# A change to a kernel

A Trainium2 kernel in raw Bass. Each change is traced through the code before it is run; then its result is given, and at the end why.

## The inputs

From the reference program:

~~~python
D_MODEL = 1024
BATCH = 1
SEQ = 512
DEPTH = 1
HEAD_DIM = 64
MIX_WIDTH = D_MODEL
ATTN_WIDTH = MIX_WIDTH // 2
ATTN_Q_HEADS = ATTN_WIDTH // HEAD_DIM
ATTN_KV_HEADS = 2
KV_WIDTH = ATTN_KV_HEADS * HEAD_DIM
WINDOW = 128
ATTN_BLOCK = 128
RWKV_WIDTH = MIX_WIDTH // 4
RWKV_HEADS = RWKV_WIDTH // HEAD_DIM
DECAY_LORA = 64
ICLR_LORA = 64
RWKV_LN_EPS = 64e-5
GLA_VAL_WIDTH = MIX_WIDTH // 4
GLA_HEADS = 4
GLA_VAL_DIM = GLA_VAL_WIDTH // GLA_HEADS
GLA_KEY_WIDTH = GLA_VAL_WIDTH // 2
GLA_KEY_DIM = GLA_KEY_WIDTH // GLA_HEADS
GLA_GATE_LORA = 16
GLA_GATE_NORMALIZER = 16.0
GLA_CHUNK = 64
IN_SPLITS = (ATTN_WIDTH, KV_WIDTH, KV_WIDTH, ATTN_WIDTH,
             3 * RWKV_WIDTH, RWKV_WIDTH,
             GLA_KEY_WIDTH, GLA_KEY_WIDTH, GLA_VAL_WIDTH, GLA_VAL_WIDTH)
IN_WIDTH = 2 * ATTN_WIDTH + 2 * KV_WIDTH + 4 * RWKV_WIDTH + 2 * GLA_KEY_WIDTH + 2 * GLA_VAL_WIDTH
NORM_EPS = 1e-6
DEPTH_2 = 2
N_META = 16
BLOCK_Q = 128
ROPE_THETA = 10000.0
RMS_EPS = 1e-6
def setup_inputs(seed=0):
    out = dict(first_inputs(seed))
    for name, value in second_inputs(seed + 1).items():
        if name != "x":
            out[name + "_2"] = value
    return out
def setup_inputs(seed=0):
    import zlib
    import numpy as np
    out = dict(_drawn_inputs(seed))
    spreads = {}
    factors = {'attn_sinks': 4.357,
     'rwkv_mu_w': 8.0,
     'rwkv_a0': 4.001,
     'rwkv_k_k': 5.165,
     'rwkv_k_a': 2.887,
     'rwkv_ln_w': 3.394,
     'rwkv_ln_b': 4.687,
     'gla_gk_b': 3.448,
     'gla_norm_w': 3.373,
     'da_lambda_q1_2': 8.0,
     'da_subln_2': 3.265,
     'dsa_norm_2': 4.327,
     'dsa_idx_k_norm_2': 5.623,
     'ffn_norm_2': 2.877,
     'ffn_conv_b_2': 2.923}
    for name, (base, spread) in spreads.items():
        noise = np.random.default_rng([zlib.crc32(name.encode()), seed]).standard_normal(out[name].shape)
        drawn = base * np.exp(spread * noise) if base else spread * noise
        out[name] = __import__('jax').numpy.asarray(drawn.astype(out[name].dtype))
    for name, factor in factors.items():
        out[name] = (out[name] * factor).astype(out[name].dtype)
    return out
~~~

## The kernel

This version passes the check below. Parts that the changes do not touch are left out, as marked.

~~~python
import math
from contextlib import ExitStack
import numpy as np
from concourse import mybir
P = 128
D = 1024
KT = D // P
T1 = 512
META = 16
T2 = T1 + META
HALF = T2 // 2
FFN = 2816
FT = FFN // P
RING = 8
RAW = 4
SPLIT = 2
# ... lines 17 to 33 left out
N_OUT = 8
N_DA = 24
N_DSA = 31
N_UP = 2 * FT
N_DOWN = 3 * KT
S_IN1 = N_ADA
S_OUT1 = S_IN1 + N_IN1
S_DA = S_OUT1 + N_OUT
S_DAO = S_DA + N_DA
S_UP0 = S_DAO + N_OUT
S_DOWN0 = S_UP0 + N_UP
S_DSA = S_DOWN0 + N_DOWN
S_DSAO = S_DSA + N_DSA
S_UP1 = S_DSAO + N_OUT
S_DOWN1 = S_UP1 + N_UP
N_SLOTS = S_DOWN1 + N_DOWN
def build(nc, ins, out_t):
# ... lines 51 to 57 left out
    def sb(name, shape, dt=F32):
        return ctx.enter_context(nc.sbuf_tensor(name, shape, dt))
    def sem(name):
        return ctx.enter_context(nc.semaphore(name))
    class Steps:
        def __init__(self, eng, counter):
            self.eng, self.counter, self.n = eng, counter, 0
        def did(self, ins):
            ins.then_inc(self.counter, 1)
            self.n += 1
            return ins
        def settle(self):
            self.eng.wait_ge(self.counter, self.n)
        def link(self, ins):
            self.did(ins)
            self.settle()
    psum = ctx.enter_context(nc.psum_tensor("banks", [P, 8, 512], F32))
# ... lines 75 to 77 left out
    ones = sb("ones", [P, P])
    identb = sb("identb", [P, P], BF16)
    causalb = sb("causalb", [P, P], BF16)
    rs = sb("rs", [P, T2])
    ada = sb("ada", [P, 24])
    small = sb("small", [P, 64])
    stat = sb("stat", [P, 4, 8])
    stat2 = sb("stat2", [P, 8])
# ... lines 86 to 110 left out
    def col(name, i=0, n=1):
        a = COL[name][0] + i
        return cols[:, a:a + n]
# ... lines 114 to 191 left out
    ARENA2 = 29376
    raw = sb("raw", [P, RAW, KT * P])
    w_hi = sb("w_hi", [P, SPLIT, KT * P], F32R)
    w_lo = sb("w_lo", [P, SPLIT, KT * P], F32R)
    hn_hi = sb("hn_hi", [P, KT, T2], F32R)
    hn_lo = sb("hn_lo", [P, KT, T2], F32R)
    sq = sb("sq", [P, 2, T2])
# ... lines 199 to 201 left out
    cosT = cb.take(T2)
    sinT = cb.take(T2)
    kz = cb.take(8, T2)
    rope_buf = cb.take(2, 4, T2)
    oT = rope_buf.rearrange("p a b t -> p (a b) t")
    vch = cb.take(2, T2)
    wch = vch[:, 0, :]
# ... lines 209 to 213 left out
    assert cb.at <= ARENA2 - 8 * 2 * T2 - 5 * 1024
    cb.at = ARENA2 - 8 * 2 * T2 - 5 * 1024
    vtok = cb.take(5, 1024)
# ... lines 217 to 222 stand in the diff
    a_lo = third.enter_context(nc.sbuf_tensor("a_lo", [P, FT, T2], F32R))
    u_in = third.enter_context(nc.sbuf_tensor("u_in", [P, 4, T2 + 2], F32))
    u_c = third.enter_context(nc.sbuf_tensor("u_c", [P, 4, T2], F32))
    third.close()
    def rope_t(i, j):
        return rope_buf[:, i % 2, j, :]
    def prob(u, c, maps=2):
        return prob_buf[:, u % 4, c, :] if maps == 2 else prob_flat[:, u % 4, :]
    def prob1(j):
        return prob_flat[:, j, :]
    w_loaded = [sem(f"w_loaded{r}") for r in range(RING)]
    raw_loaded = [sem(f"raw_loaded{r}") for r in range(RAW)]
    names = """slot_used params_in x_in consts_in meta_in out_stored dve_step act_step pool_step
# ... lines 236 to 238 left out
        g_absz g_ln g_cum g_diff g_exp g_lvl g_score g_taken g_zero g_tr g_trc g_qk g_sc g_sd g_ops g_ost g_osq g_osum g_ovar g_ostd g_done
        r_zero r_kkraw r_kksq r_kksum r_kkstd r_decay r_exps r_ready r_bon r_bonsum r_prod r_masked r_tokps r_toksb
# ... lines 241 to 248 stand in the diff
    block = ctx.enter_context(nc.Block())
    def bank(b, n=T1):
        return psum[:, b, 0:n]
    def pair(g, parts=P):
        return psum[0:parts, 2 * (g % 3):2 * (g % 3) + 2, 0:HALF]
    def halves(v):
        return v.rearrange("p (a b) -> p a b", a=2)
# ... lines 256 to 264 left out
    def y1(g):
        return y1_buf[:, g, :]
# ... lines 267 to 269 left out
    EPS = 1e-6
# ... lines 271 to 284 left out
        return banks_of(2 * (n % 3) + c if n < 4 else 2 + 2 * c, n)
    def sc_sb(v, n):
# ... lines 287 to 296 stand in the diff
                t = slice(a * HALF, (a + 1) * HALF)
                o = psum[:, 2 * (g % 3) + a, 0:HALF]
                mm(o, w[0][:, j, :], x[0][:, k, t], start=first, stop=False)
# ... lines 300 to 321 stand in the diff
            pe.wait_ge(S["v_ch"], base + j + 1)
            if j >= 1:
                pe.wait_ge(S["v_tok"], base + j)
# ... lines 325 to 327 left out
            last.then_inc(S["v_tr"], 1)
        def attention(maps, heads, base_u, base_sc):
# ... lines 330 to 369 left out
            def values(u):
                hd, n, w = units[u]
                pe.wait_ge(S["a_pt"], base_u + u + 1)
                if u >= 1:
                    pe.wait_ge(S["a_o"], base_u + u)
                e = (hd * maps // 2) * P
                for j in range(n + 1):
                    kj = TILES[j][1]
                    last = mm(psum[:, 7, 0:w], vtok[0:kj, j, e:e + P], pt[0:kj, u % 2, j * w:(j + 1) * w], start=j == 0, stop=j == n)
                last.then_inc(S["a_pv"], 1)
# ... lines 380 to 388 left out
        def residual(s0, base, first_free):
            for g in range(KT):
                w = slot(s0 + g)
                if g >= 3:
                    pe.wait_ge(S["res_done"], base + g - 2)
                else:
                    first_free(g)
# ... lines 396 to 406 stand in the diff
                if g >= 3:
                    pe.wait_ge(S["res_done"], base + g - 2)
                else:
                    pe.wait_ge(S["u_evac"], N_UP * (i + 1))
                for part in range(3):
                    w = slot(n)
                    for k in range(8 * part, min(8 * part + 8, FT)):
                        if g == 0:
                            pe.wait_ge(S["a_ready"], FT * i + k + 1)
# ... lines 416 to 426 stand in the diff
                pe.wait_ge(S["v_ch"], g - 16 + 1)
        def da_after(g):
# ... lines 429 to 436 left out
        for hd in range(8):
            pe.wait_ge(S["hd_sq"], hd + 1)
            if hd >= 3:
                pe.wait_ge(S["hd_var"], hd - 2)
            for a in range(2):
                last = mm(psum[:, 2 * (hd % 3) + a, 0:HALF], ones[:, :], prob(hd, 1)[:, a * HALF:(a + 1) * HALF], start=True, stop=True)
            last.then_inc(S["hd_sum"], 1)
# ... lines 444 to 453 stand in the diff
                pe.wait_ge(S["ki_normed"], 1)
            elif g == 6:
                pe.wait_ge(S["wi_ch"], 1)
# ... lines 457 to 475 left out
        for i, (n, hd) in enumerate([(n, hd) for n in range(1, 5) for hd in range(8)]):
# ... lines 477 to 482 left out
            else:
                for a in range(2):
                    last = mm(psum[0:16, 2 * (i % 3) + a, 0:HALF], q, ki2[:, a * HALF:(a + 1) * HALF], start=True, stop=True)
# ... lines 486 to 492 stand in the diff
                v_transpose(g - 24, 8)
        project(S_DSA, range(7, N_DSA), 4, dsa_free2, dsa_after)
        v_transpose(7, 8)
        for b in range(2):
            pe.wait_ge(scattered[b], 128 * 9)
        pe.wait_ge(S["v_tok"], 16)
        attention(1, 16, 40, 80)
# ... lines 500 to 590 stand in the diff
                m = 4 * p + r
# ... lines 592 to 604 stand in the diff
                hd, n, w = units[u]
                act.wait_ge(S["a_max"], base_u + u + 1)
# ... lines 607 to 613 left out
            def copy_pt(u):
# ... lines 615 to 620 left out
                else:
                    A(pt[:, u % 2, 0:64], psum[:, 6, 0:64], ACT.Copy)
                    A(pt[0:16, u % 2, 64:80], psum[0:16, 6, 64:80], ACT.Copy).then_inc(S["a_pt"], 1)
            def out(u):
                hd, n, w = units[u]
                act.wait_ge(S["a_pv"], base_u + u + 1)
                r = slice(0, P) if maps == 2 else slice(64 * (hd % 2), 64 * (hd % 2) + 64)
# ... lines 628 to 634 stand in the diff
                if u + LA_ACT < len(units):
                    exps(u + LA_ACT)
                copy_pt(u)
# ... lines 638 to 691 stand in the diff
            A(prob(hd, 1), oT[:, hd, :], ACT.Square).then_inc(S["hd_sq"], 1)
            if hd:
                act.wait_ge(S["hd_var"], hd)
                A(prob(hd - 1, 0), prob(hd - 1, 0), ACT.Sqrt).then_inc(S["hd_std"], 1)
            if hd >= 2:
                head_high(hd - 2)
        act.wait_ge(S["hd_var"], 8)
# ... lines 699 to 713 stand in the diff
        ahead(S_DSA + 4)
        ahead(S_DSA + 5)
# ... lines 716 to 723 stand in the diff
        for i, (n, hd) in enumerate([(n, hd) for n in range(1, 5) for hd in range(8)]):
# ... lines 725 to 727 left out
            A(sc_sb(prob1(i % 2), n), idx_bank(i, n), ACT.Relu, scale=0.125).then_inc(S["i_relu"], 1)
        act.wait_ge(S["qz_zero"], 3)
        for i in range(10, 18):
            ahead(S_DSA + 7 + 2 * (i - 10))
            if i > 10:
# ... lines 733 to 765 stand in the diff
            a, b = pair(g), pair(g + 1)
            V.tensor_tensor(halves(rope_t(i, 0)), a, cos2, ALU.mult)
# ... lines 768 to 781 stand in the diff
                hd, n, w = units[u]
# ... lines 783 to 796 left out
            def normalise(u):
# ... lines 798 to 802 left out
                if maps == 2:
                    st.did(V.tensor_scalar(s[:, 7:8], s[:, 7:8], nlam[0:w], None, ALU.mult))
                    st.link(V.tensor_scalar(p0, p0, s[:, 6:7], None, ALU.mult))
                    V.scalar_tensor_tensor(out=p0, in0=prob(u, 1)[0:w, 0:keys(n)], scalar=s[:, 7:8], in1=p0, op0=ALU.mult, op1=ALU.add).then_inc(S["a_prob"], 1)
# ... lines 807 to 810 left out
            for u in range(len(units)):
# ... lines 812 to 828 stand in the diff
                st.link(V.tensor_scalar(c, u[:, 2:T2 + 2], w[2], col("conv_b", n), ALU.mult, ALU.add))
                st.link(V.scalar_tensor_tensor(out=c, in0=u[:, 1:T2 + 1], scalar=w[1], in1=c, op0=ALU.mult, op1=ALU.add))
                V.scalar_tensor_tensor(out=c, in0=u[:, 0:T2], scalar=w[0], in1=c, op0=ALU.mult, op1=ALU.add).then_inc(S["conv_done"], 1)
                if g % 2:
# ... lines 833 to 850 stand in the diff
            V.tensor_scalar(halves(prob(hd, 0)), pair(hd), 1.0 / P, EPS, ALU.mult, ALU.add).then_inc(S["hd_var"], 1)
            ve.wait_ge(S["hd_std"], hd + 1)
# ... lines 853 to 867 stand in the diff
        ve.wait_ge(scattered[0], 128 * 5)
        for j in range(2):
            V.scalar_tensor_tensor(out=halves(rope_t(1, 2 + j)), in0=pair(4 + j), scalar=col("idx_norm", j), in1=halves(rope_t(1, 0)),
# ... lines 871 to 887 left out
        for i, (n, hd) in enumerate([(n, hd) for n in range(1, 5) for hd in range(8)]):
# ... lines 889 to 901 left out
        def take_eight(r):
# ... lines 903 to 905 left out
            st.link(V.match_replace(out=s, in_to_replace=top8[0:w, :], in_values=s, imm_value=SELECTED))
# ... lines 907 to 920 stand in the diff
    @block.sync
    def _(sp):
        sp.dma_start(cond, ins["cond"]).then_inc(S["c_in"], 16)
        sp.dma_start(cols[:, :], ins["columns"]).then_inc(S["params_in"], 16)
        for r in range(RING):
            sp.dma_start(ring[:, r, :], ins["weights"][r]).then_inc(w_loaded[r], 16)
# ... lines 927 to 946 left out
        for n in range(S_IN1 + 10, S_DA):
            refill(n)
            j = n - S_IN1 - 16
            if 0 <= j < N_GATE:
                if j:
                    sp.wait_ge(S["gate_used"], j)
                sp.dma_start(gate_w, ins["gate_w"][j]).then_inc(S["gate_in"], 16)
# ... lines 954 to 966 stand in the diff
            sp.dma_start(out_t[:, k:k + 2, :], h[:, k:k + 2, META:T2]).then_inc(S["out_stored"], 16)
        sp.wait_ge(S["out_stored"], 16 * (KT // 2))
    @block.tensor
    def _(pe):
        mm = nc.tensor.matmul
# ... lines 972 to 1055 left out
        for lv in range(8):
            if lv < 7:
                pe.wait_ge(S["g_lvl"], lv + 1)
            if lv == 0:
# ... lines 1060 to 1072 stand in the diff
            last.then_inc(S["g_tr"], 1)
        pe.wait_ge(S["g_qk"], 1)
# ... lines 1075 to 1176 left out
        st = Steps(pool, S["pool_step"])
# ... lines 1178 to 1187 left out
    def _(act):
        A = nc.scalar.activation
        st = Steps(act, S["act_step"])
# ... lines 1191 to 1225 left out
        evac(gz, 12, ACT.Identity, bias=col("gk_b")).then_inc(done, 1)
        take(13)
        evac(gq, 13, scale=32.0 ** -0.5).then_inc(done, 1)
# ... lines 1229 to 1298 left out
        for i in range(2):
# ... lines 1300 to 1317 left out
            for c in range(8):
# ... lines 1319 to 1324 left out
                A(sg[:, i, c * 64:(c + 1) * 64], psum[:, 4 + c % 2, 0:64], ACT.Copy).then_inc(S["r_ysb"], 1)
            act.wait_ge(S["r_cent"], i + 1)
            A(r_e[:, 0, :], sg[:, i, :], ACT.Square).then_inc(S["r_ysq"], 1)
            act.wait_ge(S["r_yvar"], i + 1)
            A(r_e[:, 1, :], r_e[:, 1, :], ACT.Sqrt).then_inc(S["r_ystd"], 1)
        for g in range(N_OUT):
# ... lines 1331 to 1336 stand in the diff
    @block.vector
    def _(ve):
        V = nc.vector
        st = Steps(ve, S["dve_step"])
        V.memset(ones[:, :], 1.0).then_inc(S["zero_cols"], 1)
# ... lines 1342 to 1351 left out
        V.tensor_scalar(rs[:, 0:T1], bank(1), 1.0 / D, 1e-6, ALU.mult, ALU.add).then_inc(S["norm_var"], 1)
# ... lines 1353 to 1360 left out
        st.link(V.scalar_tensor_tensor(out=small[:, 8:16], in0=ada[:, 8:16], scalar=1.0, in1=col("norm_pre", 0, 8), op0=ALU.add, op1=ALU.mult))
# ... lines 1362 to 1366 left out
            V.tensor_scalar(h1[:, k, 1:T1 + 1], h1[:, k, 1:T1 + 1], ada[:, k:k + 1], None, ALU.add).then_inc(S["hn_ready"], 1)
# ... lines 1368 to 1380 left out
        V.scalar_tensor_tensor(out=norm_tmp[:, 0:T1], in0=gz, scalar=-1.0, in1=gz, op0=ALU.mult, op1=ALU.min).then_inc(S["g_absz"], 1)
# ... lines 1382 to 1395 left out
        st.link(V.scalar_tensor_tensor(out=gz, in0=gz, scalar=0.0, in1=norm_tmp[:, 0:T1], op0=ALU.min, op1=ALU.subtract))
# ... lines 1397 to 1488 left out
        for i in range(2):
# ... lines 1490 to 1557 left out
            V.scalar_tensor_tensor(out=sg[:, i, :], in0=bank(0), scalar=-1.0 / 64, in1=sg[:, i, :], op0=ALU.mult, op1=ALU.add).then_inc(S["r_cent"], 1)
            ve.wait_ge(S["r_ysum"], i + 1)
            V.tensor_scalar(r_e[:, 1, :], bank(1), 1.0 / 64, 64e-5, ALU.mult, ALU.add).then_inc(S["r_yvar"], 1)
            ve.wait_ge(S["r_ystd"], i + 1)
            st.link(V.reciprocal(r_e[:, 1, :], r_e[:, 1, :]))
# ... lines 1563 to 1577 stand in the diff
    k, m = w.shape
# ... lines 1579 to 1593 left out
def _layout(a):
# ... lines 1595 to 1597 left out
    cut = np.cumsum([512, 128, 128, 512, 768, 256, 128, 128, 256, 256])
# ... lines 1599 to 1625 left out
    weights = np.concatenate(streams, axis=0)
# ... lines 1627 to 1636 left out
    parts = {
# ... lines 1638 to 1659 left out
def _constants():
# ... lines 1661 to 1682 left out
    return {
# ... lines 1684 to 1688 left out
        "cosT": np.tile(np.cos(ang).T, (4, 1)).astype(f32), "sinT": np.tile(np.sin(ang).T, (4, 1)).astype(f32),
    }
def kernel(**inputs):
# ... lines 1692 to 1695 left out
    ins = {k[3:]: nc.dram_tensor(k, v.shape, mybir.dt.from_np(v.dtype), kind="ExternalInput").ap() for k, v in arrays.items()}
# ... lines 1697 to 1701 left out
~~~

## The check

Each version is built for the chip and then run in the instruction-level simulator with its race detector on. The run must end, and the outputs must be finite and agree with the reference within bounds. A version can fail by a data race, a semaphore race, a deadlock, NaN or inf, wrong values, a read of memory that it has not written, or a refusal by the build. The simulator fills memory that was never written with NaN and refuses most reads of bytes that still belong to an earlier tile.

## Change 1, to the kernel above

~~~diff
--- before.py
+++ after.py
@@ -217,6 +217,12 @@
     qz = cb.take(8, 2, T2)
     qiz = vtok.rearrange("p a b -> p (a b)")[:, 0:8 * T2].rearrange("p (a b t) -> p a b t", a=4, b=2)
     second.close()
+    heads_out = ExitStack()
+    heads_out.enter_context(nc.sbuf_tensor("ahead_of_o_lo", [P, 2 * T2], F32))
+    o_lo = heads_out.enter_context(nc.sbuf_tensor("o_lo", [P, KT, T2], F32R))
+    heads_out.enter_context(nc.sbuf_tensor("ahead_of_o_hi", [P, ARENA2 - 8 * 2 * T2 - 10 * T2], F32))
+    o_hi = heads_out.enter_context(nc.sbuf_tensor("o_hi", [P, KT, T2], F32R))
+    heads_out.close()
     third = ExitStack()
     third.enter_context(nc.sbuf_tensor("tables_again", [P, 2 * T2], F32))
     a_hi = third.enter_context(nc.sbuf_tensor("a_hi", [P, FT, T2], F32R))
@@ -241,8 +247,8 @@
         r_nready r_tps r_tsb r_xps r_wps r_t1sb r_wsb r_ups r_usb r_sps r_ssb r_yps r_ysb
         r_mean r_cent r_ysq r_ysum r_yvar r_ystd r_done x_upd x1_done
             rope_in qz_zero lam_prod lam_sum lam_exp rope_read rope_done v_ch v_tr v_tok a_sc a_max a_exp a_prob a_tr a_pt a_pv a_o
-            hd_sq hd_sum hd_var hd_std hd_done res_done u_zero u_evac conv_done silu_done a_ready
-            w_hi_done w_split sq_used normed x_hi o_hi o_split prod_done a_hi_done final_done
+            hd_sq hd_sum hd_var hd_std hd_done res_done u_evac conv_done silu_done a_ready
+            w_hi_done w_split_d w_split_p sq_used x_hi o_hi o_split prod_done a_hi_done final_done
             ki_sq ki_sum ki_var ki_std ki_normed ki_done wi_ch wi_tr i_sc i_relu i_acc""".split()
     scattered = [sem(f"scattered{i}") for i in range(2)]
     S = {n: sem(n) for n in names}
@@ -287,10 +293,22 @@
         return v[:, 0:keys(n)] if n < 4 else halves(v[0:16, :])
     def hn_base(v):
         return KT * (v - 1)
+    POOL_SLOTS = range(S_DSA + 7, S_DSAO + 2)
+    def split_of(n):
+        if n in POOL_SLOTS:
+            return S["w_split_p"], n - POOL_SLOTS.start + 1
+        earlier = n - S_DA + 1
+        return S["w_split_d"], earlier if n < POOL_SLOTS.start else earlier - len(POOL_SLOTS)
+    def square_sum(v):
+        return prob1(0) if v == 2 else u_c[:, 0, :]
+    def square(v, k):
+        if k == 0:
+            return square_sum(v)
+        return prob1(1 + k % 2) if v == 2 else sq[:, k % 2, :]
     def tensor_block2(pe):
         mm = nc.tensor.matmul
         def slot(n):
-            pe.wait_ge(S["w_split"], n - S_DA + 1)
+            pe.wait_ge(*split_of(n))
             return [w[:, (n - S_DA) % SPLIT, :].rearrange("p (k m) -> p k m", k=KT) for w in (w_hi, w_lo)]
         def both(g, w, x, j, k, first, last):
             for a in range(2):
@@ -300,22 +318,22 @@
                 mm(o, w[0][:, j, :], x[1][:, k, t], start=False, stop=False)
                 ins_ = mm(o, w[1][:, j, :], x[0][:, k, t], start=False, stop=last)
             return ins_
-        def sums(v):
-            for k in range(KT):
-                pe.wait_ge(S["norm_sq"], KT * v + k + 1)
-                for a in range(2):
-                    last = mm(psum[:, 6 + a, 0:HALF], ones[:, :], sq[:, k % 2, a * HALF:(a + 1) * HALF], start=k == 0, stop=k == KT - 1)
-                last.then_inc(S["sq_used"], 1)
+        def norm_sum(v):
+            pe.wait_ge(S["sq_used"], (KT - 1) * (v - 1))
+            for a in range(2):
+                last = mm(psum[:, 6 + a, 0:HALF], ones[:, :], square_sum(v)[:, a * HALF:(a + 1) * HALF], start=True, stop=True)
+            last.then_inc(S["norm_sum"], 1)
         def project(s0, groups, v, free, after=None):
             for g in groups:
                 w = slot(s0 + g)
-                if g >= 3:
-                    free(g - 3)
+                free(g)
                 for k in range(KT):
                     if g == 0:
                         pe.wait_ge(S["hn_ready"], hn_base(v) + k + 1)
                     last = both(g, w, (hn_hi, hn_lo), k, k, k == 0, k == KT - 1)
                 last.then_inc(S["slot_used"], 1)
+                if g == 0:
+                    norm_sum(v)
                 if after:
                     after(g)
         def v_transpose(j, base):
@@ -396,11 +414,16 @@
                 for k in range(KT):
                     if g == 0:
                         pe.wait_ge(S["o_split"], base // 2 + k + 1)
-                    last = both(g, w, (hn_hi, hn_lo), k, k, k == 0, k == KT - 1)
+                    last = both(g, w, (o_hi, o_lo), k, k, k == 0, k == KT - 1)
                 last.then_inc(S["slot_used"], 1)
+        def residual_read(g, base):
+            pe.wait_ge(S["res_done"], base + (7, 8, 6)[g])
         def ffn(i, v, s_up, s_down, base):
             def free(g):
-                pe.wait_ge(S["u_evac"], N_UP * i + g + 1)
+                if g < 3:
+                    residual_read(g, base - 8)
+                else:
+                    pe.wait_ge(S["u_evac"], N_UP * i + g - 2)
             project(s_up, range(N_UP), v, free)
             n = s_down
             for g in range(KT):
@@ -416,11 +439,13 @@
                         last = both(g, w, (a_hi, a_lo), k % 8, k, k == 0, k == FT - 1)
                     last.then_inc(S["slot_used"], 1)
                     n += 1
-        sums(2)
         pe.wait_ge(S["lam_prod"], 1)
         mm(psum[:, 0, 0:2], ones[:, :], stat2[:, 0:2], start=True, stop=True).then_inc(S["lam_sum"], 1)
         pe.wait_ge(S["lam_exp"], 1)
         def da_free(g):
+            g -= 3
+            if g < 0:
+                return
             if g < 16:
                 pe.wait_ge(S["rope_read"], g // 2 + 1)
             else:
@@ -444,10 +469,12 @@
         def da_o_free(g):
             pe.wait_ge(S["hd_var"], 8)
         residual(S_DAO, 0, da_o_free)
-        sums(3)
         ffn(0, 3, S_UP0, S_DOWN0, 8)
-        sums(4)
         def dsa_free(g):
+            if g < 3:
+                residual_read(g, 8)
+                return
+            g -= 3
             if g < 4:
                 pe.wait_ge(S["rope_read"], 8 + g // 2 + 1)
             elif g < 6:
@@ -486,7 +513,7 @@
             last.then_inc(S["i_sc"], 1)
         pe.wait_ge(S["i_relu"], 32)
         def dsa_free2(g):
-            if g >= 7:
+            if g >= 10:
                 dsa_free(g)
         def dsa_after(g):
             if g > 23:
@@ -500,91 +527,60 @@
         def dsa_o_free(g):
             pe.wait_ge(S["a_max"], 120)
         residual(S_DSAO, 16, dsa_o_free)
-        sums(5)
         ffn(1, 5, S_UP1, S_DOWN1, 24)
-        sums(6)
+        norm_sum(6)
     def pool_block2(pool):
         g = nc.gpsimd
         def weight_rest(n):
             pool.wait_ge(S["w_hi_done"], n - S_DA + 1)
             w = (n - S_DA) % SPLIT
-            g.tensor_tensor(w_lo[:, w, :], raw[:, (n - S_DA) % RAW, :], w_hi[:, w, :].bitcast(F32), ALU.subtract).then_inc(S["w_split"], 1)
+            g.tensor_tensor(w_lo[:, w, :], raw[:, (n - S_DA) % RAW, :], w_hi[:, w, :].bitcast(F32), ALU.subtract).then_inc(S["w_split_p"], 1)
         def output_rests(base):
             for k in range(KT):
                 pool.wait_ge(S["o_hi"], base + k + 1)
-                g.tensor_tensor(hn_lo[:, k, :], oT[:, k, :], hn_hi[:, k, :].bitcast(F32), ALU.subtract).then_inc(S["o_split"], 1)
-        def ffn(i, s_up):
-            def product_rest(m):
-                pool.wait_ge(S["a_hi_done"], FT * i + m + 1)
-                g.tensor_tensor(a_lo[:, m, :], u_c[:, (2 * m + 1) % 4, :], a_hi[:, m, :].bitcast(F32), ALU.subtract).then_inc(S["a_ready"], 1)
-            for j in range(2, N_UP + 2):
-                weight_rest(s_up + j)
-                if j >= 5 and j % 2:
-                    product_rest((j - 5) // 2)
-            product_rest(FT - 1)
-            for j in range(N_UP + 2, N_UP + N_DOWN):
-                weight_rest(s_up + j)
-        for n in range(S_DA, S_DA + 2):
-            weight_rest(n)
+                g.tensor_tensor(o_lo[:, k, :], oT[:, k, :], o_hi[:, k, :].bitcast(F32), ALU.subtract).then_inc(S["o_split"], 1)
         pool.wait_ge(S["x1_done"], KT)
         g.memset(qz, 0.0).then_inc(S["qz_zero"], 1)
-        for n in range(S_DA + 2, S_DAO + 2):
-            weight_rest(n)
         output_rests(0)
-        for n in range(S_DAO + 2, S_UP0 + 2):
-            weight_rest(n)
-        ffn(0, S_UP0)
-        for n in range(S_DSA, S_DSA + 7):
-            weight_rest(n)
-            if n in (S_DSA + 2, S_DSA + 3):
-                half = 2 * (n - S_DSA - 2)
-                for p in range(half, half + 2):
-                    z = g.memset(qiz[:, p], 0.0)
-                if half:
-                    z.then_inc(S["qz_zero"], 1)
-            elif n in (S_DSA + 4, S_DSA + 5):
-                half = 4 * (n - S_DSA - 4)
-                for p in range(half, half + 4):
-                    z = g.memset(qz[:, p], 0.0)
-                if half:
-                    z.then_inc(S["qz_zero"], 1)
-        for n in range(S_DSA + 7, S_DSAO + 2):
+        pool.wait_ge(S["norm_var"], 5)
+        g.memset(qiz, 0.0).then_inc(S["qz_zero"], 1)
+        g.memset(qz, 0.0).then_inc(S["qz_zero"], 1)
+        for n in POOL_SLOTS:
             weight_rest(n)
         output_rests(8)
-        for n in range(S_DSAO + 2, S_UP1 + 2):
-            weight_rest(n)
-        ffn(1, S_UP1)
+    def weight_high(act, n):
+        if n >= N_SLOTS:
+            return
+        act.wait_ge(S["slot_used"], max(S_DA, n - SPLIT + 1))
+        j = n - S_DA
+        act.wait_ge(raw_loaded[j % RAW], 16 * (j // RAW + 1))
+        nc.scalar.activation(w_hi[:, j % SPLIT, :], raw[:, j % RAW, :], ACT.Copy).then_inc(S["w_hi_done"], 1)
     def act_block2(act):
         A = nc.scalar.activation
         st = Steps(act, S["act_step"])
         st.n = 1
+        act.wait_ge(S["lam_sum"], 1)
+        A(stat2[:, 2:4], psum[:, 0, 0:2], ACT.Exp).then_inc(S["lam_exp"], 1)
         act.wait_ge(S["x1_done"], KT)
         act.dma_start(cosT, ins["cosT"]).then_inc(S["rope_in"], 16)
         act.dma_start(sinT, ins["sinT"]).then_inc(S["rope_in"], 16)
-        def weight_high(n):
-            if n >= N_SLOTS:
-                return
-            if n >= S_DA + SPLIT:
-                act.wait_ge(S["slot_used"], n - SPLIT + 1)
-            j = n - S_DA
-            act.wait_ge(raw_loaded[j % RAW], 16 * (j // RAW + 1))
-            A(w_hi[:, j % SPLIT, :], raw[:, j % RAW, :], ACT.Copy).then_inc(S["w_hi_done"], 1)
         def ahead(n):
-            weight_high(n + SPLIT)
-        def squares(v, ready):
-            for k in range(KT):
-                ready(k)
-                if KT * (v - 2) + k >= 2:
-                    act.wait_ge(S["sq_used"], KT * (v - 2) + k - 1)
-                if k < 2 and v > 2:
-                    act.wait_ge(S["hn_ready"], hn_base(v - 1) + KT)
-                A(sq[:, k % 2, :], h[:, k, :], ACT.Square).then_inc(S["norm_sq"], 1)
+            weight_high(act, n + SPLIT)
+        def norm_tile(v, k, gain):
+            if v < 6:
+                A(hn_hi[:, k, :], h[:, k, :], ACT.Identity, scale=gain(k)).then_inc(S["x_hi"], 1)
+            if k >= 3:
+                act.wait_ge(S["sq_used"], (KT - 1) * (v - 2) + k - 2)
+            A(square(v, k), h[:, k, :], ACT.Square).then_inc(S["norm_sq"], 1)
+        def norm_root(v):
             act.wait_ge(S["norm_var"], v + 1)
             A(rs[:, :], rs[:, :], ACT.Sqrt).then_inc(S["norm_std"], 1)
-        def norm_highs(v):
-            for k in range(KT):
-                act.wait_ge(S["normed"], KT * (v - 2) + k + 1)
-                A(hn_hi[:, k, :], sq[:, k % 2, :], ACT.Copy).then_inc(S["x_hi"], 1)
+        def residual(v, s0, parts, base, gain=None):
+            for g in range(KT):
+                for part in range(parts):
+                    ahead(s0 + parts * g + part)
+                act.wait_ge(S["res_done"], base + g + 1)
+                norm_tile(v, g, gain)
         def scatter(i, p, dst):
             act.wait_ge(S["rope_done"], i + 1)
             for r in range(4):
@@ -592,13 +588,6 @@
                 for half, src in enumerate((rope_t(i, 0), rope_t(i, 3))):
                     at = 64 * (m % 2) + 32 * half
                     act.dma_start(dst(m)[at:at + 32], src[32 * r:32 * r + 32, :]).then_inc(scattered[i % 2], 16)
-        def values(s0, g0, base):
-            for j in range(8):
-                act.wait_ge(S["slot_used"], s0 + g0 + j + 1)
-                if j >= 2:
-                    act.wait_ge(S["v_tr"], base + j - 1)
-                A(halves(vch[:, j % 2, :]), pair(g0 + j), ACT.Copy).then_inc(S["v_ch"], 1)
-                ahead(s0 + g0 + j)
         def attention(maps, heads, base_u, base_sc):
             units = [(hd, n, w) for hd in range(heads) for n, w in TILES]
             def exps(u):
@@ -628,7 +617,7 @@
                 A(oT[r, hd * maps // 2, n * P:n * P + w], psum[r, 7, 0:w], ACT.Copy).then_inc(S["a_o"], 1)
                 if maps == 1 and u % 10 == 9:
                     act.wait_ge(S["a_o"], base_u + u + 1)
-                    A(hn_hi[:, u // 10, :], oT[:, u // 10, :], ACT.Copy).then_inc(S["o_hi"], 1)
+                    A(o_hi[:, u // 10, :], oT[:, u // 10, :], ACT.Copy).then_inc(S["o_hi"], 1)
             for u in range(LA_ACT):
                 exps(u)
             for u in range(len(units)):
@@ -638,54 +627,45 @@
                 if u:
                     out(u - 1)
             out(len(units) - 1)
-        def ffn(i, s_up):
+        def ffn(i, v, s_up):
             def product_high(m):
                 act.wait_ge(S["prod_done"], FT * i + m + 1)
                 A(a_hi[:, m, :], u_c[:, (2 * m + 1) % 4, :], ACT.Copy).then_inc(S["a_hi_done"], 1)
             for g in range(N_UP):
-                act.wait_ge(S["slot_used"], s_up + g + 1)
+                ahead(s_up + g)
                 if g == 0:
-                    act.wait_ge(S["u_zero"], i + 1)
-                if g >= 4:
-                    act.wait_ge(S["conv_done"], N_UP * i + g - 3)
-                A(halves(u_in[:, g % 4, 2:T2 + 2]), pair(g), ACT.Copy).then_inc(S["u_evac"], 1)
-                ahead(s_up + g)
+                    norm_root(v)
                 if g % 2:
                     act.wait_ge(S["conv_done"], N_UP * i + g)
                     A(u_c[:, (g - 1) % 4, :], u_c[:, (g - 1) % 4, :], ACT.Silu).then_inc(S["silu_done"], 1)
                 elif g:
                     product_high(g // 2 - 1)
             product_high(FT - 1)
-            for j in range(N_DOWN):
-                ahead(s_up + N_UP + j)
-        def x1_ready(k):
+        act.wait_ge(S["meta_in"], 16)
+        for k in range(KT):
             act.wait_ge(S["x1_done"], k + 1)
-            act.wait_ge(S["meta_in"], 16)
-        for n in range(S_DA, S_DA + SPLIT):
-            act.wait_ge(S["slot_used"], S_DA)
-            weight_high(n)
-        squares(2, x1_ready)
-        act.wait_ge(S["lam_sum"], 1)
-        A(stat2[:, 2:4], psum[:, 0, 0:2], ACT.Exp).then_inc(S["lam_exp"], 1)
-        norm_highs(2)
+            norm_tile(2, k, lambda k: col("da_norm", k))
         def to_q(m):
             return qz[:, m // 2, m % 2, :]
         def to_k(m):
             return kz[:, m // 2, :]
         for i in range(8):
             ahead(S_DA + 2 * i)
+            if i == 0:
+                norm_root(2)
             if i == 1:
                 act.wait_ge(S["qz_zero"], 1)
             if i:
                 scatter(i - 1, (i - 1) % 4, to_q if i <= 4 else to_k)
             ahead(S_DA + 2 * i + 1)
         scatter(7, 3, to_k)
-        values(S_DA, 16, 0)
+        for g in range(16, N_DA):
+            ahead(S_DA + g)
         attention(2, 8, 0, 0)
         act.wait_ge(S["a_prob"], 40)
         def head_high(hd):
             act.wait_ge(S["hd_done"], hd + 1)
-            A(hn_hi[:, hd, :], oT[:, hd, :], ACT.Copy).then_inc(S["o_hi"], 1)
+            A(o_hi[:, hd, :], oT[:, hd, :], ACT.Copy).then_inc(S["o_hi"], 1)
         for hd in range(8):
             if hd >= 2:
                 act.wait_ge(S["hd_sum"], hd - 1)
@@ -699,15 +679,15 @@
         A(prob(7, 0), prob(7, 0), ACT.Sqrt).then_inc(S["hd_std"], 1)
         head_high(6)
         head_high(7)
-        for g in range(N_OUT):
-            ahead(S_DAO + g)
-        squares(3, lambda k: act.wait_ge(S["res_done"], k + 1))
-        norm_highs(3)
-        ffn(0, S_UP0)
-        squares(4, lambda k: act.wait_ge(S["res_done"], 8 + k + 1))
-        norm_highs(4)
+        residual(3, S_DAO, 1, 0, lambda k: col("ffn_norm", k))
+        act.dma_start(cosT, ins["cosT"]).then_inc(S["rope_in"], 16)
+        act.dma_start(sinT, ins["sinT"]).then_inc(S["rope_in"], 16)
+        ffn(0, 3, S_UP0)
+        residual(4, S_DOWN0, 3, 8, lambda k: col("dsa_norm", k))
         for i in range(8, 10):
             ahead(S_DSA + 2 * i - 16)
+            if i == 8:
+                norm_root(4)
             ahead(S_DSA + 2 * i - 15)
             act.wait_ge(S["qz_zero"], 2)
             scatter(i, i - 8, lambda m: qiz[:, m // 2, m % 2, :])
@@ -716,8 +696,6 @@
         act.wait_ge(S["slot_used"], S_DSA + 6)
         A(halves(prob1(0)), pair(4), ACT.Square)
         A(halves(prob1(1)), pair(5), ACT.Square).then_inc(S["ki_sq"], 1)
-        act.wait_ge(S["slot_used"], S_DSA + 7)
-        A(halves(wch), pair(6), ACT.Copy).then_inc(S["wi_ch"], 1)
         ahead(S_DSA + 6)
         act.wait_ge(S["ki_var"], 1)
         A(rope_t(1, 0), rope_t(1, 0), ACT.Sqrt).then_inc(S["ki_std"], 1)
@@ -733,33 +711,46 @@
                 scatter(i - 1, (i - 11) % 4, to_q if i <= 14 else to_k)
             ahead(S_DSA + 8 + 2 * (i - 10))
         scatter(17, 3, to_k)
-        values(S_DSA, 23, 8)
+        for g in range(23, N_DSA):
+            ahead(S_DSA + g)
         attention(1, 16, 40, 80)
-        for g in range(N_OUT):
-            ahead(S_DSAO + g)
-        squares(5, lambda k: act.wait_ge(S["res_done"], 16 + k + 1))
-        norm_highs(5)
-        ffn(1, S_UP1)
-        squares(6, lambda k: act.wait_ge(S["res_done"], 24 + k + 1))
+        residual(5, S_DSAO, 1, 16, lambda k: col("ffn_norm", 8 + k))
+        ffn(1, 5, S_UP1)
+        residual(6, S_DOWN1, 3, 24)
+        norm_root(6)
     def vector_block2(ve, st):
         V = nc.vector
-        def norm_scale(v):
-            ve.wait_ge(S["sq_used"], KT * (v - 1))
+        def weight_low(n):
+            if n >= N_SLOTS:
+                return
+            ve.wait_ge(S["w_hi_done"], n - S_DA + 1)
+            w = (n - S_DA) % SPLIT
+            V.tensor_tensor(w_lo[:, w, :], raw[:, (n - S_DA) % RAW, :], w_hi[:, w, :].bitcast(F32), ALU.subtract).then_inc(S["w_split_d"], 1)
+        def norm_tile(v, k, gain):
+            if v < 6:
+                ve.wait_ge(S["x_hi"], KT * (v - 2) + k + 1)
+                V.scalar_tensor_tensor(out=hn_lo[:, k, :], in0=h[:, k, :], scalar=gain(k), in1=hn_hi[:, k, :].bitcast(F32),
+                                       op0=ALU.mult, op1=ALU.subtract).then_inc(S["hn_ready"], 1)
+            if k:
+                ve.wait_ge(S["norm_sq"], KT * v + k + 1)
+                if k > 1:
+                    ve.wait_ge(S["sq_used"], (KT - 1) * (v - 2) + k - 1)
+                V.tensor_tensor(square_sum(v), square_sum(v), square(v, k), ALU.add).then_inc(S["sq_used"], 1)
+        def norm_scale(v, between=None):
+            ve.wait_ge(S["norm_sum"], v + 1)
             V.tensor_scalar(halves(rs[:, :]), psum[:, 6:8, 0:HALF], 1.0 / D, EPS, ALU.mult, ALU.add).then_inc(S["norm_var"], 1)
+            if between is not None:
+                weight_low(between)
             ve.wait_ge(S["norm_std"], v + 1)
             st.link(V.reciprocal(rs[:, :], rs[:, :]))
-        def norm(v, gain):
-            norm_scale(v)
-            for k in range(KT + 1):
-                if k < KT:
-                    if k >= 2:
-                        ve.wait_ge(S["hn_ready"], hn_base(v) + k - 1)
-                    V.scalar_tensor_tensor(out=sq[:, k % 2, :], in0=h[:, k, :], scalar=gain(k), in1=rs[:, :], op0=ALU.mult, op1=ALU.mult).then_inc(S["normed"], 1)
-                if k:
-                    ve.wait_ge(S["x_hi"], KT * (v - 2) + k)
-                    V.tensor_tensor(hn_lo[:, k - 1, :], sq[:, (k - 1) % 2, :], hn_hi[:, k - 1, :].bitcast(F32), ALU.subtract).then_inc(S["hn_ready"], 1)
+        def scale_tables():
+            st.did(V.tensor_tensor(cosT, cosT, rs[:, :], ALU.mult))
+            st.link(V.tensor_tensor(sinT, sinT, rs[:, :], ALU.mult))
+        rs2 = halves(rs[:, :])
         cos2, sin2 = halves(cosT), halves(sinT)
-        def rope(i, s0, g):
+        def rope(i, s0, g, lows=True):
+            if lows and g:
+                weight_low(s0 + g + 2)
             ve.wait_ge(S["slot_used"], s0 + g + 2)
             if i >= 2:
                 ve.wait_ge(scattered[i % 2], 128 * (i // 2))
@@ -768,14 +759,24 @@
             V.tensor_tensor(halves(rope_t(i, 1)), b, sin2, ALU.mult)
             V.tensor_tensor(halves(rope_t(i, 2)), a, sin2, ALU.mult)
             V.tensor_tensor(halves(rope_t(i, 3)), b, cos2, ALU.mult).then_inc(S["rope_read"], 1)
+            if lows and g:
+                weight_low(s0 + g + 3)
             ve.wait_ge(S["rope_read"], i + 1)
             V.tensor_tensor(rope_t(i, 0), rope_t(i, 0), rope_t(i, 1), ALU.subtract)
             V.tensor_tensor(rope_t(i, 3), rope_t(i, 3), rope_t(i, 2), ALU.add).then_inc(S["rope_done"], 1)
-        def values(base):
-            for j in range(8):
+        def values(s0, g0, base, lows):
+            def to_tokens(j):
                 ve.wait_ge(S["v_tr"], base + j + 1)
                 V.tensor_copy(vtok[:, 0:4, j * P:(j + 1) * P], psum[:, 6, :].rearrange("p (n m) -> p n m", n=4))
                 V.tensor_copy(vtok[0:16, 4, j * P:(j + 1) * P], psum[0:16, 7, 0:P]).then_inc(S["v_tok"], 1)
+            for j in range(8):
+                ve.wait_ge(S["slot_used"], s0 + g0 + j + 1)
+                V.tensor_tensor(halves(vch[:, j % 2, :]), pair(g0 + j), rs2, ALU.mult).then_inc(S["v_ch"], 1)
+                if lows:
+                    weight_low(s0 + g0 + j + 2)
+                if j:
+                    to_tokens(j - 1)
+            to_tokens(7)
         def attention(maps, heads, base_u, base_sc):
             units = [(hd, n, w) for hd in range(heads) for n, w in TILES]
             def soft(u):
@@ -812,17 +813,31 @@
                 if u + LA_DVE < len(units):
                     soft(u + LA_DVE)
                 normalise(u)
-        def residual(ready, base):
+        def residual(v, s0, parts, base, gain=None):
             for g in range(KT):
-                ve.wait_ge(S["slot_used"], ready(g))
+                for part in range(parts):
+                    n = s0 + parts * g + part
+                    if part < parts - 1:
+                        weight_low(n + 2)
+                ve.wait_ge(S["slot_used"], n + 1)
                 V.tensor_tensor(halves(h[:, g, :]), halves(h[:, g, :]), pair(g), ALU.add).then_inc(S["res_done"], 1)
-        def ffn(i, s_up, s_down, base):
-            V.memset(u_in[:, :, 0:2], 0.0).then_inc(S["u_zero"], 1)
+                weight_low(n + 2)
+                norm_tile(v, g, gain)
+        def ffn(i, v, s_up, s_down, base, gain=None):
+            st.link(V.memset(u_in[:, :, 0:2], 0.0))
+            norm_scale(v, s_up + 2)
+            def product_rest(m):
+                ve.wait_ge(S["a_hi_done"], FT * i + m + 1)
+                V.tensor_tensor(a_lo[:, m, :], u_c[:, (2 * m + 1) % 4, :], a_hi[:, m, :].bitcast(F32), ALU.subtract).then_inc(S["a_ready"], 1)
             for g in range(N_UP):
                 n = N_UP * i + g
+                ve.wait_ge(S["slot_used"], s_up + g + 1)
+                V.tensor_tensor(halves(u_in[:, g % 4, 2:T2 + 2]), pair(g), rs2, ALU.mult).then_inc(S["u_evac"], 1)
+                if g == 0:
+                    weight_low(s_up + 3)
+                elif g > 1:
+                    weight_low(s_up + g + 2)
                 ve.wait_ge(S["u_evac"], n + 1)
-                if g >= 5 and g % 2:
-                    ve.wait_ge(S["a_ready"], FT * i + (g - 3) // 2)
                 w = [col("conv_w", 3 * N_UP * i + N_UP * j + g) for j in range(3)]
                 c = u_c[:, g % 4, :]
                 u = u_in[:, g % 4, :]
@@ -833,18 +848,36 @@
                     ve.wait_ge(S["silu_done"], (n + 1) // 2)
                     ve.wait_ge(S["conv_done"], n + 1)
                     V.tensor_tensor(c, u_c[:, (g - 1) % 4, :], c, ALU.mult).then_inc(S["prod_done"], 1)
-                    ve.wait_ge(S["prod_done"], (n + 1) // 2)
-            residual(lambda g: s_down + 3 * (g + 1), base)
-        V.tensor_tensor(stat2[:, 0:2], col("lam_q", 0, 2), col("lam_k", 0, 2), ALU.mult).then_inc(S["lam_prod"], 1)
-        norm(2, lambda k: col("da_norm", k))
+                elif g:
+                    product_rest(g // 2 - 1)
+            product_rest(FT - 1)
+            residual(v + 1, s_down, 3, base, gain)
+        ve.wait_ge(S["norm_sum"], 2)
+        V.tensor_scalar(rs[:, 0:T1], bank(1), 1.0 / D, 1e-6, ALU.mult, ALU.add).then_inc(S["norm_var"], 1)
+        weight_low(S_DA)
+        weight_low(S_DA + 1)
+        ve.wait_ge(S["norm_std"], 2)
+        st.link(V.reciprocal(rs[:, 0:T1], rs[:, 0:T1]))
+        scaled = st.n
+        for g in range(KT + 2):
+            if g < KT:
+                st.did(V.scalar_tensor_tensor(out=y1(g), in0=y1(g), scalar=small[:, 16 + g:17 + g], in1=rs[:, 0:T1], op0=ALU.mult, op1=ALU.mult))
+            if 0 < g <= KT:
+                ve.wait_ge(S["dve_step"], scaled + g)
+                V.tensor_tensor(h[:, g - 1, META:T2], h[:, g - 1, META:T2], y1(g - 1), ALU.add).then_inc(S["x1_done"], 1)
+            if g > 1:
+                norm_tile(2, g - 2, lambda k: col("da_norm", k))
         ve.wait_ge(S["lam_exp"], 1)
         st.link(V.tensor_tensor(stat2[:, 4:5], stat2[:, 3:4], stat2[:, 2:3], ALU.subtract))
         st.did(V.tensor_scalar(stat2[:, 4:5], stat2[:, 4:5], -LAMBDA_INIT, None, ALU.add))
         st.link(V.tensor_scalar(stat2[:, 5:6], col("subln"), 1.0 - LAMBDA_INIT, None, ALU.mult))
+        norm_scale(2, S_DA + 2)
         ve.wait_ge(S["rope_in"], 32)
+        scale_tables()
+        weight_low(S_DA + 3)
         for i in range(8):
             rope(i, S_DA, 2 * i)
-        values(0)
+        values(S_DA, 16, 0, True)
         attention(2, 8, 0, 0)
         for hd in range(8):
             ve.wait_ge(S["hd_sum"], hd + 1)
@@ -853,15 +886,23 @@
             st.link(V.reciprocal(prob(hd, 0), prob(hd, 0)))
             V.scalar_tensor_tensor(out=oT[:, hd, :], in0=oT[:, hd, :], scalar=stat2[:, 5:6], in1=prob(hd, 0), op0=ALU.mult, op1=ALU.mult).then_inc(S["hd_done"], 1)
             ve.wait_ge(S["hd_done"], hd + 1)
-        residual(lambda g: S_DAO + g + 1, 0)
-        norm(3, lambda k: col("ffn_norm", k))
-        ffn(0, S_UP0, S_DOWN0, 8)
-        norm(4, lambda k: col("dsa_norm", k))
+        residual(3, S_DAO, 1, 0, lambda k: col("ffn_norm", k))
+        ffn(0, 3, S_UP0, S_DOWN0, 8, lambda k: col("dsa_norm", k))
+        norm_scale(4, S_DSA + 2)
+        ve.wait_ge(S["rope_in"], 64)
+        scale_tables()
+        weight_low(S_DSA + 3)
         for i in range(2):
             rope(8 + i, S_DSA, 2 * i)
+        weight_low(S_DSA + 6)
+        ve.wait_ge(S["slot_used"], S_DSA + 7)
+        V.tensor_tensor(halves(wch), pair(6), rs2, ALU.mult).then_inc(S["wi_ch"], 1)
+        ve.wait_ge(scattered[1], 128 * 5)
+        st.link(V.tensor_tensor(rope_t(1, 1), rs[:, :], rs[:, :], ALU.mult))
         ve.wait_ge(S["ki_sum"], 1)
-        ve.wait_ge(scattered[1], 128 * 5)
-        V.tensor_scalar(halves(rope_t(1, 0)), psum[:, 6:8, 0:HALF], 1.0 / 256, EPS, ALU.mult, ALU.add).then_inc(S["ki_var"], 1)
+        st.link(V.scalar_tensor_tensor(out=halves(rope_t(1, 0)), in0=psum[:, 6:8, 0:HALF], scalar=1.0 / 256, in1=halves(rope_t(1, 1)),
+                                       op0=ALU.mult, op1=ALU.mult))
+        V.tensor_scalar(rope_t(1, 0), rope_t(1, 0), EPS, None, ALU.add).then_inc(S["ki_var"], 1)
         ve.wait_ge(S["ki_std"], 1)
         st.link(V.reciprocal(rope_t(1, 0), rope_t(1, 0)))
         ve.wait_ge(S["wi_ch"], 1)
@@ -907,14 +948,13 @@
             if r % 16 == 15:
                 st.link(V.tensor_scalar(s, s, SELECTED, -BIG, ALU.not_equal, ALU.mult))
         for i in range(8):
-            rope(10 + i, S_DSA, 7 + 2 * i)
+            rope(10 + i, S_DSA, 7 + 2 * i, lows=False)
             for r in range(8):
                 take_eight(8 * i + r)
-        values(8)
+        values(S_DSA, 23, 8, False)
         attention(1, 16, 40, 80)
-        residual(lambda g: S_DSAO + g + 1, 16)
-        norm(5, lambda k: col("ffn_norm", 8 + k))
-        ffn(1, S_UP1, S_DOWN1, 24)
+        residual(5, S_DSAO, 1, 16, lambda k: col("ffn_norm", 8 + k))
+        ffn(1, 5, S_UP1, S_DOWN1, 24)
         norm_scale(6)
         for k in range(KT):
             V.scalar_tensor_tensor(out=h[:, k, :], in0=h[:, k, :], scalar=col("final_norm", k), in1=rs[:, :], op0=ALU.mult, op1=ALU.mult).then_inc(S["final_done"], 1)
@@ -954,13 +994,8 @@
         sp.wait_ge(S["slot_used"], S_OUT1 + 1)
         for r in range(RAW):
             sp.dma_start(raw[:, r, :], ins["weights"][S_DA + r]).then_inc(raw_loaded[r], 16)
-        turns = (N_SLOTS - S_DA) // RAW
-        with sp.Fori(1, turns) as turn:
-            for r in range(RAW):
-                sp.wait_ge(S["w_split"], turn * RAW + (r - RAW + 1))
-                sp.dma_start(raw[:, r, :], ins["weights"][turn * RAW + (S_DA + r)]).then_inc(raw_loaded[r], 16)
-        for j in range(turns * RAW, N_SLOTS - S_DA):
-            sp.wait_ge(S["w_split"], j - RAW + 1)
+        for j in range(RAW, N_SLOTS - S_DA):
+            sp.wait_ge(*split_of(S_DA + j - RAW))
             sp.dma_start(raw[:, j % RAW, :], ins["weights"][S_DA + j]).then_inc(raw_loaded[j % RAW], 16)
         for k in range(0, KT, 2):
             sp.wait_ge(S["final_done"], k + 2)
@@ -1060,13 +1095,14 @@
                 pe.wait_ge(S["s1_out"], 16)
             else:
                 pe.wait_ge(S["g_taken"], 4 * lv)
-            for hd in range(4):
-                r = slice(32 * hd, 32 * hd + 32)
-                for c in range(4):
-                    t = slice(c * P, (c + 1) * P)
+            for c in range(4):
+                t = slice(c * P, (c + 1) * P)
+                for hd in range(4):
+                    r = slice(32 * hd, 32 * hd + 32)
                     kl, ql = (g_kl[r, lv % 2, t], g_ql[r, lv % 2, t]) if lv < 7 else (gk[r, t], gq[r, t])
-                    last = mm(psum[:, hd, c * P:(c + 1) * P], kl, ql, start=True, stop=True)
-                last.then_inc(S["g_score"], 1)
+                    last = mm(psum[:, hd, t], kl, ql, start=True, stop=True)
+                    if c == 3:
+                        last.then_inc(S["g_score"], 1)
         for j in range(2):
             for c in range(4):
                 last = nc.tensor.transpose(psum[:, 4 + j, c * P:(c + 1) * P], gv[:, j, c * P:(c + 1) * P], ident[:, :])
@@ -1331,6 +1367,8 @@
             act.wait_ge(S["slot_used"], S_OUT1 + g + 1)
             A(y1(g), bank(g), ACT.Copy)
             A(hn1[:, g, 0:T1], bank(g), ACT.Square).then_inc(S["norm_sq"], 1)
+        for n in range(S_DA, S_DA + SPLIT):
+            weight_high(act, n)
         act.wait_ge(S["norm_var"], 2)
         A(rs[:, 0:T1], rs[:, 0:T1], ACT.Sqrt).then_inc(S["norm_std"], 1)
         act_block2(act)
@@ -1563,15 +1601,7 @@
             st.link(V.scalar_tensor_tensor(out=r_e[:, 1, :], in0=sg[:, i, :], scalar=col("ln_w", i), in1=r_e[:, 1, :], op0=ALU.mult, op1=ALU.mult))
             st.link(V.scalar_tensor_tensor(out=r_e[:, 1, :], in0=r_e[:, 1, :], scalar=col("ln_b", i), in1=mix[:, 4 + i, :], op0=ALU.add, op1=ALU.add))
             V.tensor_tensor(mix[:, 4 + i, :], r_e[:, 1, :], rgate[:, i, :], ALU.mult).then_inc(S["r_done"], 1)
-        ve.wait_ge(S["norm_sum"], 2)
-        V.tensor_scalar(rs[:, 0:T1], bank(1), 1.0 / D, 1e-6, ALU.mult, ALU.add).then_inc(S["norm_var"], 1)
-        ve.wait_ge(S["norm_std"], 2)
-        st.link(V.reciprocal(rs[:, 0:T1], rs[:, 0:T1]))
-        for g in range(KT):
-            st.did(V.scalar_tensor_tensor(out=y1(g), in0=y1(g), scalar=small[:, 16 + g:17 + g], in1=rs[:, 0:T1], op0=ALU.mult, op1=ALU.mult))
-        st.settle()
-        for g in range(KT):
-            V.tensor_tensor(h[:, g, META:T2], h[:, g, META:T2], y1(g), ALU.add).then_inc(S["x1_done"], 1)
+        V.tensor_tensor(stat2[:, 0:2], col("lam_q", 0, 2), col("lam_k", 0, 2), ALU.mult).then_inc(S["lam_prod"], 1)
         vector_block2(ve, st)
     ctx.close()
 def _groups(w):
~~~

### Trace

1. The diff, hunk by hunk.
 - Arena: new overlay `o_lo` [P,8,528] and `o_hi`, opened after `second.close()` and closed before `third`.
 - Names: `u_zero`, `w_split` and `normed` go; `w_split_d` and `w_split_p` come.
 - `split_of`, `square_sum` and `square` are new. `slot` waits through `split_of`.
 - `sums` becomes `norm_sum` (banks 6 and 7, after group 0 of a projection). `project` calls `free(g)` for every g.
 - `residual` on PE reads `o_hi/o_lo`. `residual_read` guards the banks for g<3.
 - Pool keeps `w_lo` for `POOL_SLOTS` only, plus memsets and output rests.
 - ACT: `weight_high` moves out; `norm_tile` writes `hn_hi` and squares; the cos/sin tables are reloaded.
 - DVE: `weight_low`, `norm_tile` (`hn_lo` and the running sum), `scale_tables`, and evacuations scaled by `rs`.
 - Sync: an unrolled refill loop on `split_of`.
 - `g_score` matmul order is swapped. `x1` work moves into `vector_block2`, and `lam_prod` moves earlier.

2. Slot counts. T2=528, N_UP=44, N_DOWN=24. From S_DA: DA 0-23, DAO 24-31, UP0 32-75, DOWN0 76-99, DSA 100-130, DSAO 131-138, UP1 139-182, DOWN1 183-206. `POOL_SLOTS` is 107 to 132, 26 slots. Slot 106 gives d=107, slot 133 gives 134-26=108. DVE must emit 0..106, then 133..206, in order.
 - The x1 part emits 0 and 1; `norm_scale(2, S_DA+2)` emits 2; then 3. `rope` i=0 has g=0, so none; i=1 (g=2) emits 4 and 5; i=7 emits 16 and 17. `values` emits 18..25. `residual(3)` with parts=1 emits 26..33. ffn: `norm_scale` 34, g=0 35, g=1 none, g=2 gives 36, up to g=43 with 77. `residual(4)`: n=76 emits 78, through 101. `norm_scale(4)` emits 102, then 103; rope(9) with g=2 emits 104 and 105; then 106. Complete.
 - Second half: `residual(5)` from 131 emits 133..140; ffn emits 141, 142, 143..184; `residual(6)` emits 185..206, then stops at N_SLOTS. Complete.

3. ACT order of `weight_high`. It waits `slot_used >= max(S_DA, n-1)`, with slots 0 and 1 emitted before the norm_std root. Does that cycle? `slot_used` S_DA counts all slots of block one, which end with out-projection group 7. ACT's own evacuations of those precede. `norm_sum` 2 needs only the squares. DVE's first `norm_var` does not need slot 0. It closes. The write of `w_hi` over block-one memory now happens before x1; the left-out arena decides what lies there, but `w_hi` was written after the same `slot_used` wait before, so PE is past. For ACT/DVE users: `y1` and `hn1` still live then. In the old code `weight_high` ran after `x1_done`>=KT on ACT. The location of `y1_buf` and `hn1` relative to `raw`/`w_hi` is in left-out lines 86-110 and 114-191. `hn1` is read by PE for the sum of bank 1, and `raw` was already loaded at S_OUT1+1, while y1 was live.

4. `hn_hi` and `hn_lo` in `norm_tile(2)`. ACT writes `hn_hi[k]` after `x1_done` k+1 only, while DVE still scales `y1(g)` for g up to k+2 and beyond. If `y1_buf` overlapped `hn_hi`, tile 0 would be overwritten early. In the old code `hn_hi` came after all x1. The printed names do not place `y1_buf`; that is left out. ACT first waits `x1_done`>=KT before the cosT DMA ("act.wait_ge(S["x1_done"], KT)" in `act_block2`), before the x1 loop. So all of x1 is complete before ACT's tiles. Does that deadlock with DVE? DVE's loop at g=2 calls `norm_tile(2, 0)`, which waits `x_hi >= 1`. DVE queue is in order: by then it has issued x1_done for g=1 and g=2 only, so 2 increments. `x1_done` reaches 8 only at g=8. ACT waits for 8 before writing `x_hi`.

5. That must be checked exactly. DVE loop at g=2: did y1(2); wait dve_step; h[1] add gives `x1_done`=2; then `norm_tile(2,0)`: `v < 6`, so `ve.wait_ge(S["x_hi"], KT*0+0+1)`, i.e. `x_hi`>=1. Who increments `x_hi`? Only `A(hn_hi...)` in ACT's `norm_tile`. ACT's queue: after `act_block2(act)` begins: wait `lam_sum`, Exp, then `act.wait_ge(S["x1_done"], KT)`, which is a context line kept in the diff, then the two DMAs, then later `for k: act.wait_ge(x1_done, k+1); norm_tile(2,...)`. So ACT needs `x1_done`=8 before its first `x_hi`.

6. Is `x1_done` incremented elsewhere? Printed increments: only the DVE add. The Pool waits it (`pool.wait_ge(S["x1_done"], KT)`). Is it possibly larger than 8 from left-out lines? The former passing code incremented exactly KT times and waited for KT and k+1, and no printed line besides bumps it. With DVE stopped at 2, ACT stopped at 8, the wait cycle is closed: DVE waits `x_hi`, ACT waits `x1_done`. Is the ACT wait really ahead of the norm tiles in the same stream? The diff shows `act.wait_ge(S["lam_sum"], 1)`, `A(stat2...)`, the context `act.wait_ge(S["x1_done"], KT)`, DMAs on `act`, then definitions, then the loop beginning `act.wait_ge(S["meta_in"], 16)`. All are straight-line builder calls on one engine queue; the waits sit on the sequencer and, per the Trainium skill's account of each engine as one instruction stream with its own counter, the later activation cannot issue earlier.

7. Could the DVE call be delayed? `if g > 1: norm_tile(2, g - 2, ...)` runs inline in the loop body, and the next `x1_done` is issued at g=3, after the blocked wait. ScalarE and VectorE queues are strict FIFO by the Trainium skill, so nothing passes the wait. The cycle holds on every schedule.

8. Remaining places, briefly. `g_score`: hd increments now follow the c==3 matmuls in hd order; every earlier matmul completes first since the Trainium skill has matmuls completing in program order; the wait on `g_taken` is unchanged. `norm_sum(2)` on PE uses `sq_used`>=7(v-1): v=2 gives 7, seven adds; v=6 gives 35. Consistent. `rope_in` second load reaches 64. `qz_zero` counts 1, 2, 3 match. Legality: the `idx_norm` variance reads one PSUM operand with an SBUF one, fine. No fault is met earlier: block one's printed changes are the matmul order and `lam_prod`, whose reader waits.

9. Weighing: a data hazard in left-out arena lines would be only possible; the wait cycle between `x_hi` and `x1_done` at DVE trip g=2 is certain and comes at the head of block two. The forecast is that the run stops there, with Pool, PE and sync waiting behind it.

Verdict before the run: it deadlocks (chance of passing: 4 in 100).

### Result

The version deadlocked.

~~~text
DeadlockException: Deadlock detected!
simulate(): machine quiescent with 60 timeline(s) still parked — deadlock:
  core 0 I-14204: parked on SemWait { wait: SyncWait { sync_type: semaphore, id: 205, ant_name: Some("x1_done"), wait_mode: sem_ge_imm, wait_value: Some(8), wait_reg: None }, receive_overhead_ns: 35 }
  core 0 I-14747: parked on SemWait { wait: SyncWait { sync_type: semaphore, id: 205, ant_name: Some("x1_done"), wait_mode: sem_ge_imm, wait_value: Some(8), wait_reg: None }, receive_overhead_ns: 4 }
  core 0 I-18103: parked on SemWait { wait: SyncWait { sync_type: semaphore, id: 238, ant_name: Some("x_hi"), wait_mode: sem_ge_imm, wait_value: Some(1), wait_reg: None }, receive_overhead_ns: 7 }
[cut]
~~~

## Trying a fix

Steps 4 to 7 found this fault. The parked waits for `x1_done` 8 fit the ones in `act_block2` and `pool_block2`; the wait for `x_hi` 1 fits DVE's `norm_tile(2, 0)`, reached after two adds. The repair lets ACT's tiles start on their own `x1_done` counts, with the table loads behind them.

~~~diff
--- before.py
+++ after.py
@@ -562,7 +562,4 @@
         act.wait_ge(S["lam_sum"], 1)
         A(stat2[:, 2:4], psum[:, 0, 0:2], ACT.Exp).then_inc(S["lam_exp"], 1)
-        act.wait_ge(S["x1_done"], KT)
-        act.dma_start(cosT, ins["cosT"]).then_inc(S["rope_in"], 16)
-        act.dma_start(sinT, ins["sinT"]).then_inc(S["rope_in"], 16)
         def ahead(n):
             weight_high(act, n + SPLIT)
@@ -646,4 +643,6 @@
             act.wait_ge(S["x1_done"], k + 1)
             norm_tile(2, k, lambda k: col("da_norm", k))
+        act.dma_start(cosT, ins["cosT"]).then_inc(S["rope_in"], 16)
+        act.dma_start(sinT, ins["sinT"]).then_inc(S["rope_in"], 16)
         def to_q(m):
             return qz[:, m // 2, m % 2, :]
~~~

ACT's tile k now needs only `x1_done` k+1, and DVE has issued k+3 adds, at most 8, before it waits for that tile. The last tile's wait for 8 still guards both table loads, and `rope_in` still reaches 32. The new risk is memory: `hn_hi`, `hn_lo` and the `prob1` tiles are written while later `y1` tiles live, and left-out lines place `y1_buf`. The early `w_hi` writes share it. Passing is more likely than not. Chance of passing: 68 in 100.

The patched version passed the check.

The pass confirms that no wait cycle is left and that the checker found no fault in the early `hn_hi` and `prob1` writes; it was not run on a chip. The patch cures the fault and keeps the interleaved loop. It gives up table loads ahead of the norm tiles. "DVE has issued k+3 adds" is false: at g = k+2, where it waits for tile k, the loop has issued k+2 adds, and 8 for the last tile. That still covers the k+1 that the tile needs.

## Why change 1 failed

A consumer's wait for a full count may stand ahead of its replies only while the producer needs no reply before that count is complete. The rule comes from the code and the semaphore semantics; a chip would hang too, since the skill pages call the activation and vector queues strict FIFO (not run). Before the change the vector engine issued all eight adds before it waited on anything that followed the activation engine's wait.

The trace in hindsight. The forecast was right. Steps 4 to 6 decided it; the message confirms both waits and the values they wait for, and does not print the count of 2.

Step 4 is false in "ACT writes `hn_hi[k]` after `x1_done` k+1 only": in the failing version the wait for 8 comes first in that stream, as the same step then finds. Its "So all of x1 is complete before ACT's tiles" holds only as an ordering, because no such tile runs.

Step 8 lists block one's printed changes as "the matmul order and `lam_prod`", but the two early `weight_high` calls, which step 3 treats, stand there as well.

Steps 3 and 4 left the placement of `y1_buf` and `hn1` open because the arena lines are left out. The patched version makes the early `w_hi` writes of step 3 and the early `hn_hi` writes that step 4 feared, and it passed, so the checker found no fault there.

To carry over. When a loop that produced all its signals is interleaved with work that waits on the consuming engine, check every wait of that consumer that stands ahead of a reply: it may ask for no more signals than the producer issues before it waits for that reply. Here the leftover wait asked for all KT, and only two were issued before the first reply was needed.
